# A change to a kernel

A Trainium2 kernel in Tile for eight cores. Each change is traced through the code before it is run; then its result is given, and at the end why.

## The inputs

From the reference program:

~~~python
D_MODEL = 1024
BATCH = 1
SEQ = 512
DEPTH = 2
CHUNK = 64
Q_BLOCK = 128
ROPE_THETA = 10000.0
EPS = 1e-6
NEG_INF = -1e30
A_HEADS = 8
A_KV_HEADS = 2
A_HEAD_DIM = 64
A_WINDOW = 128
A_WIN_CHUNKS = A_WINDOW // CHUNK
MLA_HEADS = 8
MLA_Q_RANK = 256
MLA_KV_RANK = 128
MLA_NOPE = 64
MLA_ROPE = 32
MLA_V = 64
FOX_HEADS = 8
FOX_HEAD_DIM = 64
N_BRANCH = 3
BRANCH_WIDTH = 512
P_HEADS = 8
P_NKEYS = 128
P_EXPERTS = P_NKEYS * P_NKEYS
P_DKEY = 128
P_HALF = P_DKEY // 2
P_TOPK = 16
P_TOKEN_BLOCK = 128
IN_SIZES = (A_HEADS * A_HEAD_DIM, A_KV_HEADS * A_HEAD_DIM, A_KV_HEADS * A_HEAD_DIM,
            MLA_Q_RANK, MLA_KV_RANK, MLA_ROPE,
            FOX_HEADS * FOX_HEAD_DIM, FOX_HEADS * FOX_HEAD_DIM, FOX_HEADS * FOX_HEAD_DIM, FOX_HEADS,
            N_BRANCH * D_MODEL)
IN_COLS = sum(IN_SIZES)
kernel_name = "hybrid_chunk_causal_swa_mla_fox_peer"
~~~

The reference program's inputs, by name, type and shape, before any split over the cores:

~~~text
x: bfloat16 [1, 512, 1024]
c: bfloat16 [1, 1024]
w_ada: bfloat16 [2, 1024, 6144]
b_ada: bfloat16 [2, 6144]
norm1_g: bfloat16 [2, 1024]
norm2_g: bfloat16 [2, 1024]
w_in: bfloat16 [2, 1024, 5800]
b_gate: bfloat16 [2, 3072]
b_forget: bfloat16 [2, 8]
swa_sink: bfloat16 [2, 8]
swa_qnorm: bfloat16 [2, 64]
swa_knorm: bfloat16 [2, 64]
mla_q_norm: bfloat16 [2, 256]
mla_w_q_up: bfloat16 [2, 256, 768]
mla_kv_norm: bfloat16 [2, 128]
mla_w_kv_up: bfloat16 [2, 128, 1024]
mla_qnorm: bfloat16 [2, 96]
mla_knorm: bfloat16 [2, 96]
fox_qnorm: bfloat16 [2, 64]
fox_knorm: bfloat16 [2, 64]
w_branch: bfloat16 [2, 3, 512, 1024]
w_out: bfloat16 [2, 1024, 1024]
peer_w_q: bfloat16 [2, 1024, 1024]
peer_sub_keys: bfloat16 [2, 2, 128, 64]
peer_u: bfloat16 [2, 16384, 1024]
peer_v: bfloat16 [2, 16384, 1024]
~~~

## The kernel

This version passes the check below. Parts that the changes do not touch are left out, as marked.

~~~python
import numpy as np
import ml_dtypes
import concourse.bass as bass
from concourse import mybir
A = mybir.AluOpType
AF = mybir.ActivationFunctionType
AX = mybir.AxisListType
BF = mybir.dt.bfloat16
F16 = mybir.dt.float16
F32 = mybir.dt.float32
U32 = mybir.dt.uint32
I32 = mybir.dt.int32
G8 = [list(range(8))]
CORES = ("core_a", "core_b", "hbm")
S = 512
NEG = -1e30
EPS = 1e-6
def input_shard_spec():
    return {
        "x": (None, None, CORES),
        "norm1_g": (None, CORES),
        "norm2_g": (None, CORES),
# ... lines 23 to 36 left out
    def rope(dim):
        inv = (10000.0 ** (-np.arange(0, dim, 2, dtype=np.float32) / dim)).astype(np.float32)
        ang = pos[:, None] * inv[None, :]
        cs, sn = np.cos(ang).astype(np.float32), np.sin(ang).astype(np.float32)
        c = np.concatenate([cs, cs], 1)
        s = np.concatenate([-sn, sn], 1)
        t = np.stack([c, s], 0).reshape(2, 4, 128, dim)
        return np.ascontiguousarray(t.transpose(2, 0, 1, 3))
# ... lines 45 to 64 left out
def kernel(tc, ins, outs):
    nc = tc.nc
    out = outs[0]
    V, SC, PE, GP, SY = nc.vector, nc.scalar, nc.tensor, nc.gpsimd, nc.sync
    pid = nc.sync.partition_id()
    hd = [nc.inline_tensor(v, name=k) for k, v in _consts().items()]
    dts = [F32, F16, BF, F32, F32]
    w_in = ins["w_in"]
    from contextlib import ExitStack
    with ExitStack() as root:
        P0 = root.enter_context(tc.sbuf_pool(name="p0", bufs=1))
        PS = root.enter_context(tc.psum_pool(name="ps", bufs=1))
        def pst(dt=F32, n=512, tag="m"):
            bufs = {"m": 6, "u": 2}[tag]
            return PS.tile([128, n], dt, name="ps_" + tag, tag=tag, bufs=bufs)
        def T(pool, name, shape, dt, bufs=1):
            return pool.tile(shape, dt, name=name, tag=name, bufs=bufs)
        cts = []
        for h, dt in zip(hd, dts):
            t = T(P0, "cst_" + str(len(cts)), list(h.shape), dt)
            SY.dma_start(out=t[:], in_=h[:, :])
            cts.append(t)
        c32, c16, cbf, cra, crb = cts
        id32, tri, ones32 = c32[:, 0:128], c32[:, 128:256], c32[:, 256:384]
        id16 = c16[:, 0:128]
        iotaX = c16[:, 128:1152].rearrange("p (j t) -> p j t", t=8)
        iotaA = c16[:, 1152:2176].rearrange("p (a k) -> p a k", a=16)
        idbf, onesbf = cbf[:, 0:128], cbf[:, 128:256]
        m_causal, m_chunk, m_swa = cbf[:, 256:384], cbf[:, 384:512], cbf[:, 512:768]
        ropea = cra[:].rearrange("p (c t d) -> p c t d", c=2, t=4)
        ropeb = crb[:].rearrange("p (c t d) -> p c t d", c=2, t=4)
        epst = T(P0, "epst", [128, 1], F32)
        V.memset(epst[:], EPS)
        def coll(dst, src, pat, kind="repeat"):
            with tc.collective(replica_groups=G8, shared_outs=[dst], sems=1) as cc:
                inc = cc.remote_dma_broadcast_einops(dst, src, remote_sem=cc.sems[0], **{kind: pat})
                cc.wait_inc(cc.sems[0], 16, acquire=[dst])
        def rsqrt(pool, name, ss, n, scale, parts=128):
            w = T(pool, name + "_nw", [128, 4, n], F32)
            x, y, t = w[0:parts, 0], w[0:parts, 1], w[0:parts, 2]
            V.tensor_scalar(x, ss, scale, EPS, A.mult, A.add)
            V.tensor_scalar(t.bitcast(U32), x.bitcast(U32), 1, None, A.logical_shift_right)
            V.tensor_scalar(y.bitcast(I32), t.bitcast(I32), -1.0, 1597463007.0, A.mult, A.add)
            for _ in range(2):
                V.scalar_tensor_tensor(t, x, -0.5, y, A.mult, A.mult)
                V.tensor_tensor(t, t, y, A.mult)
                V.scalar_tensor_tensor(y, t, 1.5, y, A.add, A.mult)
            return y
        rows = T(P0, "rows", [30, 128], BF)
        for l in range(2):
            SY.dma_start(out=rows[l * 6:(l + 1) * 6, :],
                         in_=ins["b_ada"][l, :].rearrange("(m d) -> m d", m=6)[:, bass.ds(pid * 128, 128)])
            SY.dma_start(out=rows[12 + l:13 + l, :], in_=ins["norm1_g"][l:l + 1, :])
            SY.dma_start(out=rows[14 + l:15 + l, :], in_=ins["norm2_g"][l:l + 1, :])
            SY.dma_start(out=rows[16 + 3 * l:19 + 3 * l, :],
                         in_=ins["b_gate"][l, :].rearrange("(m d) -> m d", m=3)[:, bass.ds(pid * 128, 128)])
        SY.dma_start(out=rows[22:30, :], in_=ins["c"][0, :].rearrange("(k d) -> k d", k=8))
        xin = T(P0, "xin", [128, 4, 128], BF)
        SY.dma_start(out=xin[:], in_=ins["x"][0].rearrange("(t p) d -> p t d", p=128))
        gcols = [("swa_qnorm", 64), ("fox_qnorm", 64), ("swa_knorm", 64), ("fox_knorm", 64),
                 ("mla_qnorm", 96), ("mla_knorm", 96), ("swa_sink", 1), ("b_forget", 1),
                 ("mla_q_norm", 256), ("mla_kv_norm", 128)]
        growt = T(P0, "grow", [1, 2, 834], BF)
        for l in range(2):
            o = 0
            for nme, n in gcols:
                SY.dma_start(out=growt[0:1, l, o:o + n], in_=ins[nme][l:l + 1, :])
                o += n
        keysn = T(P0, "keysn", [128, 2, 2, 64], BF)
        for l in range(2):
            SY.dma_start(out=keysn[:, l], in_=ins["peer_sub_keys"][l].rearrange("c k d -> k c d"))
        pt = pst(BF, 1024)
        PE.transpose(pt[:, 0:30], rows[:, :], idbf[0:30, 0:30])
        rowT = T(P0, "rowT", [128, 30], F32)
# ... lines 139 to 148 left out
        def ada(l, pool):
            pm = pst()
            for hf in range(2):
                w = T(pool, "un", [128, 8, 512], BF, bufs=4)
                for q in range(3):
                    m = hf * 3 + q
                    SY.dma_start(out=w[:, :, q * 128:(q + 1) * 128],
                                 in_=ins["w_ada"][l].rearrange("(k p) c -> p k c", p=128)[:, :, bass.ds(pid * 128 + m * 1024, 128)])
                    for k in range(8):
                        PE.matmul(pm[:, m * 2:m * 2 + 2], w[:, k, q * 128:(q + 1) * 128], chl[:, k, :],
                                  start=(k == 0), stop=(k == 7))
            md = T(P0, f"mod{l}", [128, 10], F32)
            pm3 = pm[:, 0:12].rearrange("p (m c) -> p m c", c=2)
            V.tensor_reduce(md[:, 0:6], pm3, axis=AX.X, op=A.add)
            V.tensor_tensor(md[:, 0:6], md[:, 0:6], rowT[:, l * 6:l * 6 + 6], A.add)
            for q, (sc, gr) in enumerate(((1, 12 + l), (4, 14 + l))):
                V.scalar_tensor_tensor(md[:, 6 + q:7 + q], md[:, sc:sc + 1], 1.0, rowT[:, gr:gr + 1], A.add, A.mult)
            V.tensor_scalar(md[:, 8:9], md[:, 2:3], 0.5, None, A.mult)
            return md
# ... lines 168 to 171 left out
        V.tensor_copy(xT[:], px[:, 0:512])
        gains = []
        keysT = []
        for l in range(2):
            gt = T(P0, f"gain{l}", [128, 834], F32)
            pg = pst()
            PE.matmul(pg[:, 0:512], onesbf[0:1, :], growt[0:1, l, 0:512], start=True, stop=True)
            pg2 = pst()
            PE.matmul(pg2[:, 0:322], onesbf[0:1, :], growt[0:1, l, 512:834], start=True, stop=True)
            SC.mul(gt[:, 0:128], pg[:, 0:128], 0.125)
            SC.copy(gt[:, 128:256], pg[:, 128:256])
            SC.mul(gt[:, 256:352], pg[:, 256:352], 96.0 ** -0.5)
            SC.copy(gt[:, 352:512], pg[:, 352:512])
            SC.copy(gt[:, 512:834], pg2[:, 0:322])
            gains.append(gt)
            kt_ = T(P0, f"keysT{l}", [128, 128], BF)
            pk = pst(BF, 1024)
            PE.transpose(pk[:, 0:128], keysn[:, l].rearrange("p c d -> p (c d)"), idbf)
            V.tensor_copy(kt_[:], pk[:, 0:128])
            keysT.append(kt_)
        def load_win(dst, l, c0, n):
            SY.dma_start(out=dst, in_=w_in[l].rearrange("(k p) c -> p k c", p=128)[:, :, bass.ds(c0, n)])
        def norm_stage(l, a, sh, hilo, hdst):
            with tc.sbuf_pool(name=f"nrm{l}{hilo}", bufs=1) as NP:
                sq = T(NP, "sq", [128, S], F32)
                SC.activation(sq[:], xT[:], AF.Square)
                pss = pst()
                for t in range(4):
                    PE.matmul(pss[:, t:t + 1], sq[:, t * 128:(t + 1) * 128], ones32[:, 0:1], start=True, stop=True)
                ssr = T(NP, "ssr", [128, 4], F32)
                V.tensor_copy(ssr[:], pss[:, 0:4])
                ssa = T(NP, "ssa", [128, 8, 4], F32)
                coll(ssa[:], ssr[:], "R p f -> S p R f")
                sst = T(NP, "sst", [128, 4], F32)
                V.tensor_reduce(sst[:], ssa[:].rearrange("p r f -> p f r"), axis=AX.X, op=A.add)
                r4 = rsqrt(NP, "r4", sst[:], 4, 1.0 / 1024)
                r = pst()
                for t in range(4):
                    PE.matmul(r[:, t * 128:(t + 1) * 128], r4[:, t:t + 1].broadcast_to([128, 128]), id32, start=True, stop=True)
                h = T(NP, "h", [128, S], F32)
                V.tensor_tensor(h[:], xT[:], r[:], A.mult)
                if hilo:
                    V.tensor_scalar(h[:], h[:], a, sh, A.mult, A.add)
                    SC.copy(hdst[:, 0, :], h[:])
                    V.tensor_tensor(hdst[:, 1, :], h[:], hdst[:, 0, :], A.subtract)
                else:
                    V.tensor_scalar(hdst[:, 0, :], h[:], a, sh, A.mult, A.add)
        def load_weights(l):
            wtl = T(P0, "w16", [128, 8, 1024], BF)
            wlat, wtok = wtl[:, :, 0:384], wtl[:, :, 384:801]
            SY.dma_start(out=wlat, in_=w_in[l].rearrange("(k p) c -> p k c", p=128)[:, :, 768:1152])
            load_win(wtok[:, :, 0:64], l, pid * 64, 64)
            load_win(wtok[:, :, 64:128], l, pid * 64 + 1184, 64)
            load_win(wtok[:, :, 128:192], l, (pid // 4) * 64 + 512, 64)
            load_win(wtok[:, :, 192:256], l, pid * 64 + 1696, 64)
            SY.dma_start(out=wtok[:, :, 256:288], in_=w_in[l].rearrange("(k p) c -> p k c", p=128)[:, :, 1152:1184])
            load_win(wtok[:, :, 288:289], l, pid + 2720, 1)
            load_win(wtok[:, :, 289:353], l, (pid // 4) * 64 + 640, 64)
            load_win(wtok[:, :, 353:417], l, pid * 64 + 2208, 64)
            wqup = T(P0, "wqup", [128, 2, 96], BF)
            SY.dma_start(out=wqup[:], in_=ins["mla_w_q_up"][l].rearrange("(k p) c -> p k c", p=128))
            wkvup = T(P0, "wkvup", [128, 128], BF)
            SY.dma_start(out=wkvup[:], in_=ins["mla_w_kv_up"][l])
            wgate = T(P0, "wgate", [128, 8, 384], BF)
            for i in range(3):
                load_win(wgate[:, :, i * 128:(i + 1) * 128], l, pid * 128 + 2728 + 1024 * i, 128)
            wb = T(P0, "wb", [64, 3, 8, 128], BF)
            for i in range(3):
                SY.dma_start(out=wb[:, i], in_=ins["w_branch"][l, i].rearrange("(r p) c -> p r c", p=64))
            wo = T(P0, "wo", [128, 8, 128], BF)
            SY.dma_start(out=wo[:], in_=ins["w_out"][l].rearrange("(k p) c -> p k c", p=128))
            return wlat, wtok, wqup, wkvup, wgate, wb, wo
        mods = [None, None]
        W = None
        for l in range(2):
            gt = gains[l]
            with ExitStack() as ph:
                PA = ph.enter_context(tc.sbuf_pool(name=f"pa{l}", bufs=1, reuse_waits="tile"))
                if l == 0:
                    mods[0] = ada(0, PA)
                    W = load_weights(0)
                wlat, wtok, wqup, wkvup, wgate, wb, wo = W
                md = mods[l]
                uT = T(P0, "uT", [128, 8, 2048], BF)
                uns = []
                for b in range(4):
                    un = T(PA, "un", [128, 4, 1024], BF, bufs=4)
                    SY.dma_start(out=un[:], in_=ins["peer_u"][l].rearrange("(b e p) d -> b p e d", b=4, p=128)[b])
                    uns.append(un)
                hsl = T(PA, "hsl", [128, 2, S], F16)
                norm_stage(l, md[:, 6:7], md[:, 0:1], True, hsl)
                hown = T(PA, "hown", [128, 8, 2, 64], F16)
                coll(hown[:], hsl[:].rearrange("p h (s t) -> p h s t", s=8), "R p h S t -> S p R h t", "rearrange")
                hall = T(PA, "hall", [128, 8, 2, S], F16)
                coll(hall[:], hsl[:], "R p h t -> S p R h t")
                gate = T(PA, "gate", [128, 3, S], F16)
                vtok = T(PA, "vtok", [128, 3, 4, 64], F16)
                with ExitStack() as ph1:
                    P1 = ph1.enter_context(tc.sbuf_pool(name=f"pa1{l}", bufs=1))
                    pl = pst()
                    for n_, (k, hl) in enumerate((k, hl) for k in range(8) for hl in range(2)):
                        PE.matmul(pl[0:64, 0:384], hown[:, k, hl, :], wlat[:, k, :], start=(n_ == 0), stop=(n_ == 15))
                    lat = T(P1, "lat", [64, 384], F32)
                    SC.copy(lat[:], pl[0:64, 0:384])
                    junk = T(P1, "junk", [64, 384], F32)
                    lss = T(P1, "lss", [64, 2], F32)
                    SC.activation(junk[:, 0:256], lat[:, 0:256], AF.Square, accum_out=lss[:, 0:1], scale=1.0 / 16)
                    SC.activation(junk[:, 256:384], lat[:, 256:384], AF.Square, accum_out=lss[:, 1:2], scale=128.0 ** -0.5)
# ... lines 280 to 298 left out
                        SC.copy(qkv[:, t], pp[:, 0:289])
                        SC.copy(vtok[:, 0, t], pp[:, 289:353])
                        SC.copy(vtok[:, 2, t], pp[:, 353:417])
                    fz = T(P1, "fz", [128, 4, 4], F32)
                    V.tensor_scalar(fz[:, 0], qkv[:, :, 288], gt[:, 449:450], None, A.add)
                    V.tensor_scalar(fz[:, 1], fz[:, 0], -1.0, None, A.mult)
                    V.tensor_tensor(fz[:, 1], fz[:, 1], fz[:, 0], A.min)
# ... lines 306 to 336 left out
                        V.tensor_tensor(t2[:, :, 0:32], x[:, :, 32:64], ropea[:, 1, :, 0:32], A.mult)
                        V.tensor_tensor(t2[:, :, 32:64], x[:, :, 0:32], ropea[:, 1, :, 32:64], A.mult)
                        V.tensor_tensor(x, t1, t2, A.add)
                    mq = T(P1, "mq", [128, 4, 2, 96], F32)
                    for t in range(4):
                        pq = pst()
                        n_ = 0
                        for c in range(2):
                            for hl in range(2):
                                PE.matmul(pq[:, 0:96], lall[:, hl * 3 + c, 2 * t:2 * t + 2, :], wqup[:, c, :], start=(n_ == 0), stop=(n_ == 3))
                                n_ += 1
                        for hl in range(2):
                            PE.matmul(pq[:, 96:224], lall[:, hl * 3 + 2, 2 * t:2 * t + 2, :], wkvup[:], start=(hl == 0), stop=(hl == 1))
                        SC.copy(mq[:, t, 0, :], pq[:, 0:96])
                        SC.copy(mq[:, t, 1, 0:64], pq[:, 96:160])
                        SC.copy(vtok[:, 1, t], pq[:, 160:224])
                    V.tensor_copy(mq[:, :, 1, 64:96], qkv[:, :, 256:288])
                    mqg = mq[:].rearrange("p t g d -> p (t g) d")
                    ms = T(P1, "ms", [128, 8, 96], F32)
                    SC.activation(ms[:], mqg, AF.Square)
                    mr = T(P1, "mr", [128, 8], F32)
                    V.tensor_reduce(mr[:], ms[:], axis=AX.X, op=A.add)
                    mr = rsqrt(P1, "mrn", mr[:], 8, 1.0 / 96)
                    V.tensor_tensor(mqg, mqg, mr.unsqueeze(2).broadcast_to([128, 8, 96]), A.mult)
                    V.tensor_tensor(mq[:].rearrange("p t g d -> p t (g d)"), mq[:].rearrange("p t g d -> p t (g d)"),
# ... lines 362 to 383 left out
                            nc.any.tensor_copy(z[0:dims[b], :], pz[0:dims[b], :])
                            lst.append(z)
                    osend = T(PA, "osend", [64, 3, S], F16)
                    items = [(b, t) for b in (0, 2, 1) for t in range(4)]
                    live = {}
                    pos = {}
                    def stage_a(b, t):
                        ps = pst()
                        D = dims[b]
                        qs = qT[b][0:D, t * 128:(t + 1) * 128]
                        k0 = max(0, t - 1) * 128 if b == 0 else 0
                        n = (t + 1) * 128 - k0
                        nn = n
                        PE.matmul(ps[:, 0:n], qs, kT[b][0:D, k0:k0 + n], start=True, stop=False)
                        if b == 0:
                            PE.matmul(ps[:, 0:n], idbf, m_swa[:, 256 - n:256], start=False, stop=True)
                            nn = n + 1
                            V.tensor_copy(ps[:, n:n + 1], gt[:, 448:449])
                        else:
                            PE.matmul(ps[:, n - 128:n], idbf, m_chunk if b == 1 else m_causal, start=False, stop=True)
                        st = T(P1, "st", [128, 3], F32, bufs=4)
                        V.tensor_reduce(st[:, 0:1], ps[:, 0:nn], axis=AX.X, op=A.max, negate=True)
                        pr = T(P1, "pr", [128, 516], F16, bufs=4)
                        SC.activation(pr[:, 0:nn], ps[:, 0:nn], AF.Exp, bias=st[:, 0:1], accum_out=st[:, 1:2])
                        V.reciprocal(st[:, 2:3], st[:, 1:2])
                        V.tensor_scalar(pr[:, 0:n], pr[:, 0:n], st[:, 2:3], None, A.mult)
                        live[b, t] = (pr, k0, n)
                    def stage_c(b, t):
                        pr, k0, n = live[b, t]
                        ptp = pst(F16, 1024)
                        for j in range(n // 128):
                            PE.transpose(ptp[:, j * 128:(j + 1) * 128], pr[:, j * 128:(j + 1) * 128], id16)
                        pT = T(P1, "pT", [128, 512], F16, bufs=4)
                        nc.any.tensor_copy(pT[:, 0:n], ptp[:, 0:n])
                        live[b, t] = (pT, k0, n)
                    def stage_d(b, t):
                        pT, k0, n = live.pop((b, t))
                        if t == 0:
                            pos[b] = pst()
                        po = pos[b]
                        for j in range(n // 128):
                            PE.matmul(po[0:64, t * 128:(t + 1) * 128], vtok[:, b, k0 // 128 + j, :], pT[:, j * 128:(j + 1) * 128],
                                      start=(j == 0), stop=(j == n // 128 - 1))
                        if t == 3:
                            nc.any.tensor_copy(osend[:, b, :], po[0:64, :])
                    for step in range(len(items) + 3):
                        if step < len(items):
                            stage_a(*items[step])
                        if 2 <= step < len(items) + 2:
                            stage_c(*items[step - 2])
                        if step >= 3:
                            stage_d(*items[step - 3])
                for i in range(3):
                    pg = pst(tag="u")
                    for k in range(8):
                        PE.matmul(pg[:], wgate[:, k, i * 128:(i + 1) * 128], hall[:, k, 0, :], start=(k == 0), stop=(k == 7))
                    SC.activation(gate[:, i], pg[:], AF.Tanh, scale=0.5, bias=rowT[:, 16 + 3 * l + i:17 + 3 * l + i])
                for i in range(16):
                    pu = pst(BF, 1024, "u")
                    for k in range(8):
                        PE.transpose(pu[:, k * 128:(k + 1) * 128], uns[i // 4][:, i % 4, k * 128:(k + 1) * 128], idbf)
                    nc.any.tensor_copy(uT[:, :, i * 128:(i + 1) * 128], pu[:].rearrange("p (k e) -> p k e", k=8))
                if l == 0:
                    mods[1] = ada(1, PA)
                wq = T(P0, "w16", [128, 8, 1024], BF)
                SY.dma_start(out=wq[:], in_=ins["peer_w_q"][l].rearrange("(k p) c -> p k c", p=128))
                with ExitStack() as ph2:
                    P2 = ph2.enter_context(tc.sbuf_pool(name=f"pa2{l}", bufs=1))
                    oall = T(P2, "oall", [64, 8, 3, S], F16)
                    coll(oall[:].rearrange("p r b t -> p r (b t)"), osend[:].rearrange("p b t -> p (b t)"), "R p f -> S p R f")
                    y = T(P2, "y", [128, 3, S], F32)
                    for i in range(3):
                        pb = pst()
                        for r in range(8):
                            PE.matmul(pb[:], wb[:, i, r, :], oall[:, r, i, :], start=(r == 0), stop=(r == 7))
                        V.scalar_tensor_tensor(y[:, i], gate[:, i], 1.0, pb[:], A.add, A.mult)
                    V.tensor_tensor(y[:, 0], y[:, 0], y[:, 1], A.add)
                    ys = T(P2, "ys", [128, S], F16)
                    V.tensor_tensor(ys[:], y[:, 0], y[:, 2], A.add)
                    yall = T(P2, "yall", [128, 8, S], F16)
                    coll(yall[:], ys[:], "R p f -> S p R f")
                    pm = pst()
                    for r in range(8):
                        PE.matmul(pm[:], wo[:, r, :], yall[:, r, :], start=(r == 0), stop=(r == 7))
                    V.scalar_tensor_tensor(xT[:], pm[:], md[:, 8:9], xT[:], A.mult, A.add)
            with ExitStack() as ph:
                PB = ph.enter_context(tc.sbuf_pool(name=f"pb{l}", bufs=1, reuse_waits="tile"))
                hs2 = T(PB, "hs2", [128, 1, S], F16)
                norm_stage(l, md[:, 7:8], md[:, 3:4], False, hs2)
                h2own = T(PB, "h2own", [128, 8, 64], F16)
                coll(h2own[:], hs2[:, 0].rearrange("p (s t) -> p s t", s=8), "R p S t -> S p R t", "rearrange")
                h2 = T(PB, "h2", [128, 8, S], F16)
                coll(h2[:], hs2[:, 0], "R p t -> S p R t")
                vt = T(PB, "vt", [128, 16, 1024], BF)
                GP.tensor_copy(vt[0:1, 0:16:4, 0:1], h2[0:1, 0:1, 0:4].rearrange("p a b -> p b a"))
                for b in range(4):
                    SY.dma_start(out=vt[:, b * 4:(b + 1) * 4], in_=ins["peer_v"][l].rearrange("(b e p) d -> b p e d", b=4, p=128)[b])
                ge = T(PB, "ge", [128, 16, S], F16)
                grecv = [T(PB, f"grecv{hh}", [128, 8, 16, 32], F16) for hh in range(2)]
                with ExitStack() as pbx:
# ... lines 484 to 498 left out
                        SC.copy(sc[:, c].rearrange("p b c -> p (b c)"), pz[:])
                    if l == 0:
                        W = load_weights(1)
                    sv = T(P1, "sv", [128, 2, 4, 16], F32)
                    si = T(P1, "si", [128, 2, 4, 16], U32)
                    six = T(P1, "six", [128, 2, 16, 4, 16], F16)
                    for c in range(2):
# ... lines 506 to 510 left out
                            V.match_replace(w_[:], sv[:, c, m, 0:8], s_, NEG)
                            V.max(sv[:, c, m, 8:16], w_[:])
                            V.max_index(si[:, c, m, 8:16], sv[:, c, m, 8:16], w_[:])
                        SC.copy(six[:, c], si[:, c].rearrange("p m a -> p a m").unsqueeze(3).broadcast_to([128, 16, 4, 16]))
                    cand = T(P1, "cand", [128, 4, 112], F32)
                    for m in range(4):
                        V.tensor_tensor(cand[:, m, 0:64].rearrange("p (a b) -> p a b", a=4),
# ... lines 518 to 569 left out
                    for hh in range(2):
                        gsend = T(P1, f"gsend{hh}", [128, 128, 32], F16)
                        for q in range(4):
                            t0 = hh * 32 + q * 8
                            oj = T(P1, "oj", [128, 128, 8], F16, bufs=2)
                            oi = T(P1, "oi", [128, 128, 8], F16, bufs=2)
                            def bc(c):
                                return kv[:, c, t0:t0 + 8].unsqueeze(1).broadcast_to([128, 128, 8])
                            V.tensor_tensor(oj[:], iotaX, bc(1), A.is_equal)
# ... lines 579 to 593 left out
                with ExitStack() as pbx:
                    P2 = pbx.enter_context(tc.sbuf_pool(name=f"pb2{l}", bufs=1, reuse_waits="tile"))
                    gev = ge[:].rearrange("p i (r h t) -> p i r h t", r=8, h=2)
                    xv = xT[:].rearrange("p (r h t) -> p r h t", r=8, h=2)
                    for hh in range(2):
# ... lines 599 to 603 left out
                        for d2 in range(4):
                            pv = pst()
                            for dd in range(2):
                                d = d2 * 2 + dd
                                for i in range(16):
                                    PE.matmul(pv[:, dd * 256:(dd + 1) * 256], vt[:, i, d * 128:(d + 1) * 128],
                                              at[:, i].rearrange("p r t -> p (r t)"), start=(i == 0), stop=(i == 15))
                            nc.any.tensor_copy(psd[:, d2 * 2:d2 * 2 + 2].rearrange("p d t -> p (d t)"), pv[:])
                        prc = T(P2, f"prc{hh}", [128, 8, 256], F16)
# ... lines 613 to 618 left out
        with tc.sbuf_pool(name="pout", bufs=1) as PO:
# ... lines 620 to 630 left out
~~~

## The check

Each version is built for the chip and then run in the instruction-level simulator with its race detector on. The run must end, and the outputs must be finite and agree with the reference within bounds. A version can fail by a data race, a semaphore race, a deadlock, NaN or inf, wrong values, a read of memory that it has not written, or a refusal by the build. The simulator fills memory that was never written with NaN and refuses most reads of bytes that still belong to an earlier tile. Tile gives a tile its slot at its first write; tiles of one tag take their slots in the order in which the code first writes them, while other ready work may be reordered; a deadlock over slots is found when the kernel is built.

## Change 1, to the kernel above

~~~diff
--- before.py
+++ after.py
@@ -79,26 +79,16 @@
             return PS.tile([128, n], dt, name="ps_" + tag, tag=tag, bufs=bufs)
         def T(pool, name, shape, dt, bufs=1):
             return pool.tile(shape, dt, name=name, tag=name, bufs=bufs)
-        cts = []
-        for h, dt in zip(hd, dts):
-            t = T(P0, "cst_" + str(len(cts)), list(h.shape), dt)
-            SY.dma_start(out=t[:], in_=h[:, :])
-            cts.append(t)
-        c32, c16, cbf, cra, crb = cts
-        id32, tri, ones32 = c32[:, 0:128], c32[:, 128:256], c32[:, 256:384]
-        id16 = c16[:, 0:128]
-        iotaX = c16[:, 128:1152].rearrange("p (j t) -> p j t", t=8)
-        iotaA = c16[:, 1152:2176].rearrange("p (a k) -> p a k", a=16)
-        idbf, onesbf = cbf[:, 0:128], cbf[:, 128:256]
-        m_causal, m_chunk, m_swa = cbf[:, 256:384], cbf[:, 384:512], cbf[:, 512:768]
-        ropea = cra[:].rearrange("p (c t d) -> p c t d", c=2, t=4)
-        ropeb = crb[:].rearrange("p (c t d) -> p c t d", c=2, t=4)
-        epst = T(P0, "epst", [128, 1], F32)
-        V.memset(epst[:], EPS)
         def coll(dst, src, pat, kind="repeat"):
             with tc.collective(replica_groups=G8, shared_outs=[dst], sems=1) as cc:
                 inc = cc.remote_dma_broadcast_einops(dst, src, remote_sem=cc.sems[0], **{kind: pat})
                 cc.wait_inc(cc.sems[0], 16, acquire=[dst])
+        def coll2(d0, s0, p0, d1, s1, p1):
+            with tc.collective(replica_groups=G8, shared_outs=[d0, d1], sems=2) as cc:
+                cc.remote_dma_broadcast_einops(d0, s0, remote_sem=cc.sems[0], rearrange=p0)
+                cc.remote_dma_broadcast_einops(d1, s1, remote_sem=cc.sems[1], repeat=p1)
+                cc.wait_inc(cc.sems[0], 16, acquire=[d0])
+                cc.wait_inc(cc.sems[1], 16, acquire=[d1])
         def rsqrt(pool, name, ss, n, scale, parts=128):
             w = T(pool, name + "_nw", [128, 4, n], F32)
             x, y, t = w[0:parts, 0], w[0:parts, 1], w[0:parts, 2]
@@ -110,29 +100,32 @@
                 V.tensor_tensor(t, t, y, A.mult)
                 V.scalar_tensor_tensor(y, t, 1.5, y, A.add, A.mult)
             return y
-        rows = T(P0, "rows", [30, 128], BF)
-        for l in range(2):
-            SY.dma_start(out=rows[l * 6:(l + 1) * 6, :],
-                         in_=ins["b_ada"][l, :].rearrange("(m d) -> m d", m=6)[:, bass.ds(pid * 128, 128)])
-            SY.dma_start(out=rows[12 + l:13 + l, :], in_=ins["norm1_g"][l:l + 1, :])
-            SY.dma_start(out=rows[14 + l:15 + l, :], in_=ins["norm2_g"][l:l + 1, :])
-            SY.dma_start(out=rows[16 + 3 * l:19 + 3 * l, :],
-                         in_=ins["b_gate"][l, :].rearrange("(m d) -> m d", m=3)[:, bass.ds(pid * 128, 128)])
-        SY.dma_start(out=rows[22:30, :], in_=ins["c"][0, :].rearrange("(k d) -> k d", k=8))
         xin = T(P0, "xin", [128, 4, 128], BF)
         SY.dma_start(out=xin[:], in_=ins["x"][0].rearrange("(t p) d -> p t d", p=128))
-        gcols = [("swa_qnorm", 64), ("fox_qnorm", 64), ("swa_knorm", 64), ("fox_knorm", 64),
-                 ("mla_qnorm", 96), ("mla_knorm", 96), ("swa_sink", 1), ("b_forget", 1),
-                 ("mla_q_norm", 256), ("mla_kv_norm", 128)]
-        growt = T(P0, "grow", [1, 2, 834], BF)
+        cts = [T(P0, "cst_" + str(i), list(h.shape), dt) for i, (h, dt) in enumerate(zip(hd, dts))]
+        for i in (2, 0):
+            SC.dma_start(out=cts[i][:], in_=hd[i][:, :])
+        rows = T(P0, "rows", [30, 128], BF)
+        SC.dma_start(out=rows[22:30, :], in_=ins["c"][0, :].rearrange("(k d) -> k d", k=8))
+        pid_a = nc.scalar.partition_id()
         for l in range(2):
-            o = 0
-            for nme, n in gcols:
-                SY.dma_start(out=growt[0:1, l, o:o + n], in_=ins[nme][l:l + 1, :])
-                o += n
-        keysn = T(P0, "keysn", [128, 2, 2, 64], BF)
-        for l in range(2):
-            SY.dma_start(out=keysn[:, l], in_=ins["peer_sub_keys"][l].rearrange("c k d -> k c d"))
+            SC.dma_start(out=rows[l * 6:(l + 1) * 6, :],
+                         in_=ins["b_ada"][l, :].rearrange("(m d) -> m d", m=6)[:, bass.ds(pid_a * 128, 128)])
+            SC.dma_start(out=rows[12 + l:13 + l, :], in_=ins["norm1_g"][l:l + 1, :])
+            SC.dma_start(out=rows[14 + l:15 + l, :], in_=ins["norm2_g"][l:l + 1, :])
+            SC.dma_start(out=rows[16 + 3 * l:19 + 3 * l, :],
+                         in_=ins["b_gate"][l, :].rearrange("(m d) -> m d", m=3)[:, bass.ds(pid_a * 128, 128)])
+        for i in (3, 4, 1):
+            SC.dma_start(out=cts[i][:], in_=hd[i][:, :])
+        c32, c16, cbf, cra, crb = cts
+        id32, tri, ones32 = c32[:, 0:128], c32[:, 128:256], c32[:, 256:384]
+        id16 = c16[:, 0:128]
+        iotaX = c16[:, 128:1152].rearrange("p (j t) -> p j t", t=8)
+        iotaA = c16[:, 1152:2176].rearrange("p (a k) -> p a k", a=16)
+        idbf, onesbf = cbf[:, 0:128], cbf[:, 128:256]
+        m_causal, m_chunk, m_swa = cbf[:, 256:384], cbf[:, 384:512], cbf[:, 512:768]
+        ropea = cra[:].rearrange("p (c t d) -> p c t d", c=2, t=4)
+        ropeb = crb[:].rearrange("p (c t d) -> p c t d", c=2, t=4)
         pt = pst(BF, 1024)
         PE.transpose(pt[:, 0:30], rows[:, :], idbf[0:30, 0:30])
         rowT = T(P0, "rowT", [128, 30], F32)
@@ -149,7 +142,7 @@
         def ada(l, pool):
             pm = pst()
             for hf in range(2):
-                w = T(pool, "un", [128, 8, 512], BF, bufs=4)
+                w = T(P0, "un", [128, 8, 512], BF, bufs=4)
                 for q in range(3):
                     m = hf * 3 + q
                     SY.dma_start(out=w[:, :, q * 128:(q + 1) * 128],
@@ -172,23 +165,36 @@
         V.tensor_copy(xT[:], px[:, 0:512])
         gains = []
         keysT = []
-        for l in range(2):
-            gt = T(P0, f"gain{l}", [128, 834], F32)
-            pg = pst()
-            PE.matmul(pg[:, 0:512], onesbf[0:1, :], growt[0:1, l, 0:512], start=True, stop=True)
-            pg2 = pst()
-            PE.matmul(pg2[:, 0:322], onesbf[0:1, :], growt[0:1, l, 512:834], start=True, stop=True)
-            SC.mul(gt[:, 0:128], pg[:, 0:128], 0.125)
-            SC.copy(gt[:, 128:256], pg[:, 128:256])
-            SC.mul(gt[:, 256:352], pg[:, 256:352], 96.0 ** -0.5)
-            SC.copy(gt[:, 352:512], pg[:, 352:512])
-            SC.copy(gt[:, 512:834], pg2[:, 0:322])
-            gains.append(gt)
-            kt_ = T(P0, f"keysT{l}", [128, 128], BF)
-            pk = pst(BF, 1024)
-            PE.transpose(pk[:, 0:128], keysn[:, l].rearrange("p c d -> p (c d)"), idbf)
-            V.tensor_copy(kt_[:], pk[:, 0:128])
-            keysT.append(kt_)
+        def load_gains(pool):
+            gcols = [("swa_qnorm", 64), ("fox_qnorm", 64), ("swa_knorm", 64), ("fox_knorm", 64),
+                     ("mla_qnorm", 96), ("mla_knorm", 96), ("swa_sink", 1), ("b_forget", 1),
+                     ("mla_q_norm", 256), ("mla_kv_norm", 128)]
+            growt = T(pool, "grow", [1, 2, 834], BF)
+            for l in range(2):
+                o = 0
+                for nme, n in gcols:
+                    SY.dma_start(out=growt[0:1, l, o:o + n], in_=ins[nme][l:l + 1, :])
+                    o += n
+            keysn = T(pool, "keysn", [128, 2, 2, 64], BF)
+            for l in range(2):
+                SY.dma_start(out=keysn[:, l], in_=ins["peer_sub_keys"][l].rearrange("c k d -> k c d"))
+            for l in range(2):
+                gt = T(P0, f"gain{l}", [128, 834], F32)
+                pg = pst()
+                PE.matmul(pg[:, 0:512], onesbf[0:1, :], growt[0:1, l, 0:512], start=True, stop=True)
+                pg2 = pst()
+                PE.matmul(pg2[:, 0:322], onesbf[0:1, :], growt[0:1, l, 512:834], start=True, stop=True)
+                SC.mul(gt[:, 0:128], pg[:, 0:128], 0.125)
+                SC.copy(gt[:, 128:256], pg[:, 128:256])
+                SC.mul(gt[:, 256:352], pg[:, 256:352], 96.0 ** -0.5)
+                SC.copy(gt[:, 352:512], pg[:, 352:512])
+                SC.copy(gt[:, 512:834], pg2[:, 0:322])
+                gains.append(gt)
+                kt_ = T(P0, f"keysT{l}", [128, 128], BF)
+                pk = pst(BF, 1024)
+                PE.transpose(pk[:, 0:128], keysn[:, l].rearrange("p c d -> p (c d)"), idbf)
+                V.tensor_copy(kt_[:], pk[:, 0:128])
+                keysT.append(kt_)
         def load_win(dst, l, c0, n):
             SY.dma_start(out=dst, in_=w_in[l].rearrange("(k p) c -> p k c", p=128)[:, :, bass.ds(c0, n)])
         def norm_stage(l, a, sh, hilo, hdst):
@@ -232,6 +238,9 @@
             SY.dma_start(out=wqup[:], in_=ins["mla_w_q_up"][l].rearrange("(k p) c -> p k c", p=128))
             wkvup = T(P0, "wkvup", [128, 128], BF)
             SY.dma_start(out=wkvup[:], in_=ins["mla_w_kv_up"][l])
+            if l == 0:
+                with tc.sbuf_pool(name="gl", bufs=1) as GLP:
+                    load_gains(GLP)
             wgate = T(P0, "wgate", [128, 8, 384], BF)
             for i in range(3):
                 load_win(wgate[:, :, i * 128:(i + 1) * 128], l, pid * 128 + 2728 + 1024 * i, 128)
@@ -241,30 +250,57 @@
             wo = T(P0, "wo", [128, 8, 128], BF)
             SY.dma_start(out=wo[:], in_=ins["w_out"][l].rearrange("(k p) c -> p k c", p=128))
             return wlat, wtok, wqup, wkvup, wgate, wb, wo
+        def load_u(l):
+            us = []
+            for b in range(4):
+                un = T(P0, "un", [128, 4, 1024], BF, bufs=4)
+                for e in range(2):
+                    SY.dma_start(out=un[:, 2 * e:2 * e + 2], in_=ins["peer_u"][l].rearrange("(b e p) d -> b p e d", b=8, p=128)[2 * b + e])
+                us.append(un)
+            return us
         mods = [None, None]
         W = None
         for l in range(2):
-            gt = gains[l]
             with ExitStack() as ph:
                 PA = ph.enter_context(tc.sbuf_pool(name=f"pa{l}", bufs=1, reuse_waits="tile"))
                 if l == 0:
                     mods[0] = ada(0, PA)
                     W = load_weights(0)
+                else:
+                    uns = uns_next
                 wlat, wtok, wqup, wkvup, wgate, wb, wo = W
+                gt = gains[l]
                 md = mods[l]
                 uT = T(P0, "uT", [128, 8, 2048], BF)
-                uns = []
-                for b in range(4):
-                    un = T(PA, "un", [128, 4, 1024], BF, bufs=4)
-                    SY.dma_start(out=un[:], in_=ins["peer_u"][l].rearrange("(b e p) d -> b p e d", b=4, p=128)[b])
-                    uns.append(un)
+                if l == 0:
+                    uns = load_u(0)
                 hsl = T(PA, "hsl", [128, 2, S], F16)
                 norm_stage(l, md[:, 6:7], md[:, 0:1], True, hsl)
                 hown = T(PA, "hown", [128, 8, 2, 64], F16)
-                coll(hown[:], hsl[:].rearrange("p h (s t) -> p h s t", s=8), "R p h S t -> S p R h t", "rearrange")
                 hall = T(PA, "hall", [128, 8, 2, S], F16)
-                coll(hall[:], hsl[:], "R p h t -> S p R h t")
+                coll2(hown[:], hsl[:].rearrange("p h (s t) -> p h s t", s=8), "R p h S t -> S p R h t",
+                      hall[:], hsl[:], "R p h t -> S p R h t")
                 gate = T(PA, "gate", [128, 3, S], F16)
+                y = T(PA, "y", [128, 2, S], F32)
+                oalls = []
+                def gate_mm(i):
+                    pg = pst(tag="u")
+                    for k in range(8):
+                        last = PE.matmul(pg[:], wgate[:, k, i * 128:(i + 1) * 128], hall[:, k, 0, :], start=(k == 0), stop=(k == 7))
+                    SC.activation(gate[:, i], pg[:], AF.Tanh, scale=0.5, bias=rowT[:, 16 + 3 * l + i:17 + 3 * l + i])
+                    return last
+                def branch(i):
+                    pb = pst()
+                    for r in range(8):
+                        last = PE.matmul(pb[:], wb[:, i, r, :], oalls[i][:, r, :], start=(r == 0), stop=(r == 7))
+                    V.scalar_tensor_tensor(y[:, int(i > 0)], gate[:, i], 1.0, pb[:], A.add, A.mult)
+                    return last
+                def u_transposes(i0, i1):
+                    for i in range(i0, i1):
+                        pu = pst(BF, 1024, "u")
+                        for k in range(8):
+                            PE.transpose(pu[:, k * 128:(k + 1) * 128], uns[i // 4][:, i % 4, k * 128:(k + 1) * 128], idbf)
+                        nc.any.tensor_copy(uT[:, :, i * 128:(i + 1) * 128], pu[:].rearrange("p (k e) -> p k e", k=8))
                 vtok = T(PA, "vtok", [128, 3, 4, 64], F16)
                 with ExitStack() as ph1:
                     P1 = ph1.enter_context(tc.sbuf_pool(name=f"pa1{l}", bufs=1))
@@ -273,7 +309,7 @@
                         PE.matmul(pl[0:64, 0:384], hown[:, k, hl, :], wlat[:, k, :], start=(n_ == 0), stop=(n_ == 15))
                     lat = T(P1, "lat", [64, 384], F32)
                     SC.copy(lat[:], pl[0:64, 0:384])
-                    junk = T(P1, "junk", [64, 384], F32)
+                    junk = T(P1, "sqt", [128, 4, 4, 64], F32)[0:64].rearrange("p a b c -> p (a b c)")
                     lss = T(P1, "lss", [64, 2], F32)
                     SC.activation(junk[:, 0:256], lat[:, 0:256], AF.Square, accum_out=lss[:, 0:1], scale=1.0 / 16)
                     SC.activation(junk[:, 256:384], lat[:, 256:384], AF.Square, accum_out=lss[:, 1:2], scale=128.0 ** -0.5)
@@ -299,6 +335,19 @@
                         SC.copy(qkv[:, t], pp[:, 0:289])
                         SC.copy(vtok[:, 0, t], pp[:, 289:353])
                         SC.copy(vtok[:, 2, t], pp[:, 353:417])
+                    mq = T(P1, "mq", [128, 4, 2, 96], F32)
+                    for t in range(4):
+                        pq = pst()
+                        n_ = 0
+                        for c in range(2):
+                            for hl in range(2):
+                                PE.matmul(pq[:, 0:96], lall[:, hl * 3 + c, 2 * t:2 * t + 2, :], wqup[:, c, :], start=(n_ == 0), stop=(n_ == 3))
+                                n_ += 1
+                        for hl in range(2):
+                            PE.matmul(pq[:, 96:224], lall[:, hl * 3 + 2, 2 * t:2 * t + 2, :], wkvup[:], start=(hl == 0), stop=(hl == 1))
+                        SC.copy(mq[:, t, 0, :], pq[:, 0:96])
+                        SC.copy(mq[:, t, 1, 0:64], pq[:, 96:160])
+                        SC.copy(vtok[:, 1, t], pq[:, 160:224])
                     fz = T(P1, "fz", [128, 4, 4], F32)
                     V.tensor_scalar(fz[:, 0], qkv[:, :, 288], gt[:, 449:450], None, A.add)
                     V.tensor_scalar(fz[:, 1], fz[:, 0], -1.0, None, A.mult)
@@ -337,25 +386,12 @@
                         V.tensor_tensor(t2[:, :, 0:32], x[:, :, 32:64], ropea[:, 1, :, 0:32], A.mult)
                         V.tensor_tensor(t2[:, :, 32:64], x[:, :, 0:32], ropea[:, 1, :, 32:64], A.mult)
                         V.tensor_tensor(x, t1, t2, A.add)
-                    mq = T(P1, "mq", [128, 4, 2, 96], F32)
-                    for t in range(4):
-                        pq = pst()
-                        n_ = 0
-                        for c in range(2):
-                            for hl in range(2):
-                                PE.matmul(pq[:, 0:96], lall[:, hl * 3 + c, 2 * t:2 * t + 2, :], wqup[:, c, :], start=(n_ == 0), stop=(n_ == 3))
-                                n_ += 1
-                        for hl in range(2):
-                            PE.matmul(pq[:, 96:224], lall[:, hl * 3 + 2, 2 * t:2 * t + 2, :], wkvup[:], start=(hl == 0), stop=(hl == 1))
-                        SC.copy(mq[:, t, 0, :], pq[:, 0:96])
-                        SC.copy(mq[:, t, 1, 0:64], pq[:, 96:160])
-                        SC.copy(vtok[:, 1, t], pq[:, 160:224])
                     V.tensor_copy(mq[:, :, 1, 64:96], qkv[:, :, 256:288])
                     mqg = mq[:].rearrange("p t g d -> p (t g) d")
-                    ms = T(P1, "ms", [128, 8, 96], F32)
-                    SC.activation(ms[:], mqg, AF.Square)
+                    ms = T(P1, "sqt", [128, 4, 4, 64], F32)[:].rearrange("p a b c -> p (a b c)")[:, 0:768].rearrange("p (g d) -> p g d", d=96)
+                    SC.activation(ms, mqg, AF.Square)
                     mr = T(P1, "mr", [128, 8], F32)
-                    V.tensor_reduce(mr[:], ms[:], axis=AX.X, op=A.add)
+                    V.tensor_reduce(mr[:], ms, axis=AX.X, op=A.add)
                     mr = rsqrt(P1, "mrn", mr[:], 8, 1.0 / 96)
                     V.tensor_tensor(mqg, mqg, mr.unsqueeze(2).broadcast_to([128, 8, 96]), A.mult)
                     V.tensor_tensor(mq[:].rearrange("p t g d -> p t (g d)"), mq[:].rearrange("p t g d -> p t (g d)"),
@@ -384,6 +420,8 @@
                             nc.any.tensor_copy(z[0:dims[b], :], pz[0:dims[b], :])
                             lst.append(z)
                     osend = T(PA, "osend", [64, 3, S], F16)
+                    for b in range(3):
+                        oalls.append(None)
                     items = [(b, t) for b in (0, 2, 1) for t in range(4)]
                     live = {}
                     pos = {}
@@ -394,7 +432,7 @@
                         k0 = max(0, t - 1) * 128 if b == 0 else 0
                         n = (t + 1) * 128 - k0
                         nn = n
-                        PE.matmul(ps[:, 0:n], qs, kT[b][0:D, k0:k0 + n], start=True, stop=False)
+                        first = PE.matmul(ps[:, 0:n], qs, kT[b][0:D, k0:k0 + n], start=True, stop=False)
                         if b == 0:
                             PE.matmul(ps[:, 0:n], idbf, m_swa[:, 256 - n:256], start=False, stop=True)
                             nn = n + 1
@@ -403,11 +441,12 @@
                             PE.matmul(ps[:, n - 128:n], idbf, m_chunk if b == 1 else m_causal, start=False, stop=True)
                         st = T(P1, "st", [128, 3], F32, bufs=4)
                         V.tensor_reduce(st[:, 0:1], ps[:, 0:nn], axis=AX.X, op=A.max, negate=True)
-                        pr = T(P1, "pr", [128, 516], F16, bufs=4)
+                        pr = T(P1, "pr", [128, 516], F16, bufs=3)
                         SC.activation(pr[:, 0:nn], ps[:, 0:nn], AF.Exp, bias=st[:, 0:1], accum_out=st[:, 1:2])
                         V.reciprocal(st[:, 2:3], st[:, 1:2])
                         V.tensor_scalar(pr[:, 0:n], pr[:, 0:n], st[:, 2:3], None, A.mult)
                         live[b, t] = (pr, k0, n)
+                        return first
                     def stage_c(b, t):
                         pr, k0, n = live[b, t]
                         ptp = pst(F16, 1024)
@@ -426,58 +465,54 @@
                                       start=(j == 0), stop=(j == n // 128 - 1))
                         if t == 3:
                             nc.any.tensor_copy(osend[:, b, :], po[0:64, :])
+                            oalls[b] = T(PA, "oall", [64, 8, S], F16, bufs=2)
+                            coll(oalls[b][:], osend[:, b, :], "R p f -> S p R f")
                     for step in range(len(items) + 3):
                         if step < len(items):
-                            stage_a(*items[step])
+                            anchor = stage_a(*items[step])
                         if 2 <= step < len(items) + 2:
                             stage_c(*items[step - 2])
                         if step >= 3:
                             stage_d(*items[step - 3])
-                for i in range(3):
-                    pg = pst(tag="u")
-                    for k in range(8):
-                        PE.matmul(pg[:], wgate[:, k, i * 128:(i + 1) * 128], hall[:, k, 0, :], start=(k == 0), stop=(k == 7))
-                    SC.activation(gate[:, i], pg[:], AF.Tanh, scale=0.5, bias=rowT[:, 16 + 3 * l + i:17 + 3 * l + i])
-                for i in range(16):
-                    pu = pst(BF, 1024, "u")
-                    for k in range(8):
-                        PE.transpose(pu[:, k * 128:(k + 1) * 128], uns[i // 4][:, i % 4, k * 128:(k + 1) * 128], idbf)
-                    nc.any.tensor_copy(uT[:, :, i * 128:(i + 1) * 128], pu[:].rearrange("p (k e) -> p k e", k=8))
-                if l == 0:
-                    mods[1] = ada(1, PA)
+                        if step in (2, 4, 6):
+                            with tc.issue_after(anchor.ins):
+                                gate_mm((0, 2, 1)[step // 2 - 1])
                 wq = T(P0, "w16", [128, 8, 1024], BF)
                 SY.dma_start(out=wq[:], in_=ins["peer_w_q"][l].rearrange("(k p) c -> p k c", p=128))
                 with ExitStack() as ph2:
                     P2 = ph2.enter_context(tc.sbuf_pool(name=f"pa2{l}", bufs=1))
-                    oall = T(P2, "oall", [64, 8, 3, S], F16)
-                    coll(oall[:].rearrange("p r b t -> p r (b t)"), osend[:].rearrange("p b t -> p (b t)"), "R p f -> S p R f")
-                    y = T(P2, "y", [128, 3, S], F32)
-                    for i in range(3):
-                        pb = pst()
-                        for r in range(8):
-                            PE.matmul(pb[:], wb[:, i, r, :], oall[:, r, i, :], start=(r == 0), stop=(r == 7))
-                        V.scalar_tensor_tensor(y[:, i], gate[:, i], 1.0, pb[:], A.add, A.mult)
+                    with tc.issue_after(anchor.ins):
+                        branch(0)
+                        branch(2)
+                        u_transposes(0, 6)
                     V.tensor_tensor(y[:, 0], y[:, 0], y[:, 1], A.add)
+                    bl = branch(1)
                     ys = T(P2, "ys", [128, S], F16)
-                    V.tensor_tensor(ys[:], y[:, 0], y[:, 2], A.add)
+                    V.tensor_tensor(ys[:], y[:, 0], y[:, 1], A.add)
+                    with tc.issue_after(bl.ins):
+                        u_transposes(6, 11)
                     yall = T(P2, "yall", [128, 8, S], F16)
                     coll(yall[:], ys[:], "R p f -> S p R f")
                     pm = pst()
                     for r in range(8):
-                        PE.matmul(pm[:], wo[:, r, :], yall[:, r, :], start=(r == 0), stop=(r == 7))
+                        bl = PE.matmul(pm[:], wo[:, r, :], yall[:, r, :], start=(r == 0), stop=(r == 7))
+                    with tc.issue_after(bl.ins):
+                        u_transposes(11, 16)
+                    if l == 0:
+                        mods[1] = ada(1, PA)
                     V.scalar_tensor_tensor(xT[:], pm[:], md[:, 8:9], xT[:], A.mult, A.add)
             with ExitStack() as ph:
                 PB = ph.enter_context(tc.sbuf_pool(name=f"pb{l}", bufs=1, reuse_waits="tile"))
                 hs2 = T(PB, "hs2", [128, 1, S], F16)
                 norm_stage(l, md[:, 7:8], md[:, 3:4], False, hs2)
                 h2own = T(PB, "h2own", [128, 8, 64], F16)
-                coll(h2own[:], hs2[:, 0].rearrange("p (s t) -> p s t", s=8), "R p S t -> S p R t", "rearrange")
                 h2 = T(PB, "h2", [128, 8, S], F16)
-                coll(h2[:], hs2[:, 0], "R p t -> S p R t")
+                coll2(h2own[:], hs2[:, 0].rearrange("p (s t) -> p s t", s=8), "R p S t -> S p R t",
+                      h2[:], hs2[:, 0], "R p t -> S p R t")
                 vt = T(PB, "vt", [128, 16, 1024], BF)
-                GP.tensor_copy(vt[0:1, 0:16:4, 0:1], h2[0:1, 0:1, 0:4].rearrange("p a b -> p b a"))
-                for b in range(4):
-                    SY.dma_start(out=vt[:, b * 4:(b + 1) * 4], in_=ins["peer_v"][l].rearrange("(b e p) d -> b p e d", b=4, p=128)[b])
+                GP.tensor_copy(vt[0:1, 0:16:2, 0:1], h2[0:1, 0:1, 0:8].rearrange("p a b -> p b a"))
+                for b in range(8):
+                    SY.dma_start(out=vt[:, b * 2:(b + 1) * 2], in_=ins["peer_v"][l].rearrange("(b e p) d -> b p e d", b=8, p=128)[b])
                 ge = T(PB, "ge", [128, 16, S], F16)
                 grecv = [T(PB, f"grecv{hh}", [128, 8, 16, 32], F16) for hh in range(2)]
                 with ExitStack() as pbx:
@@ -499,6 +534,7 @@
                         SC.copy(sc[:, c].rearrange("p b c -> p (b c)"), pz[:])
                     if l == 0:
                         W = load_weights(1)
+                        uns_next = load_u(1)
                     sv = T(P1, "sv", [128, 2, 4, 16], F32)
                     si = T(P1, "si", [128, 2, 4, 16], U32)
                     six = T(P1, "six", [128, 2, 16, 4, 16], F16)
@@ -511,7 +547,7 @@
                             V.match_replace(w_[:], sv[:, c, m, 0:8], s_, NEG)
                             V.max(sv[:, c, m, 8:16], w_[:])
                             V.max_index(si[:, c, m, 8:16], sv[:, c, m, 8:16], w_[:])
-                        SC.copy(six[:, c], si[:, c].rearrange("p m a -> p a m").unsqueeze(3).broadcast_to([128, 16, 4, 16]))
+                        GP.tensor_copy(six[:, c], si[:, c].rearrange("p m a -> p a m").unsqueeze(3).broadcast_to([128, 16, 4, 16]))
                     cand = T(P1, "cand", [128, 4, 112], F32)
                     for m in range(4):
                         V.tensor_tensor(cand[:, m, 0:64].rearrange("p (a b) -> p a b", a=4),
~~~

### Trace

1. Hunks in order.
 - Constants move to `SC.dma_start`; `epst` is dropped; `coll2` is added (two semaphores, two shared outputs).
 - `rows` is loaded on the ACT queue with `pid_a`; `growt` and `keysn` leave P0.
 - `ada` takes `w` from P0, tag `un`, bufs=4, instead of the PA pool.
 - `load_gains` is called inside `load_weights(0)` with pool `gl`.
 - `load_u` fills `un` from P0, and `gt = gains[l]` moves down.
 - `hown` and `hall` go through `coll2`; `y` `[128,2,S]` is in PA; `gate_mm`, `branch` and `u_transposes` are defined.
 - `junk` and `ms` share tag `sqt`; the `mq` block moves up; `pr` goes to bufs=3.
 - `oall` becomes three tiles in PA, bufs=2, one collective per branch.
 - `issue_after` orders gate matmuls, branches and transposes; `ada(1)` moves late.
 - Phase B: `coll2`, `vt` in eight DMAs, `uns_next = load_u(1)`, and `six` copied by GpSimd.

2. Constants and rows. Is any tile read before it is written? `cts[2]` and `cts[0]` are loaded, then all of `rows` (0:12, 12:16, 16:22, 22:30 make 30 rows), then 3, 4 and 1. The transpose of `rows` and its `idbf` come afterwards in code. No printed line uses `epst`, since `rsqrt` takes the literal `EPS`. Lines 139 to 148 are left out.

3. Gains. `gains` is appended for both layers inside `load_weights(0)`, and `gt = gains[l]` now follows it. `keysT` is filled in the same call. In `gl`, `growt` is written by the twenty row DMAs (64·4+96·2+1+1+256+128 = 834 columns) before the two matmuls read 0:512 and 512:834. All columns are covered.

4. `coll2`. Could one wait be met by the other's increments? `remote_sem=cc.sems[0]` goes with `wait_inc(cc.sems[0], 16, acquire=[d0])`, and `sems[1]` goes with `d1`. The semaphores are separate, so neither broadcast fills the other's count.

5. Slots of `un`. First writes in code order: `ada(0)` w0→slot 0, w1→1; `load_u(0)` u0→2, u1→3, u2→0, u3→1; `ada(1)` w0→2, w1→3; `load_u(1)` takes 0, 1, 2, 3. u2 waits for the `ada(0)` matmuls. `ada(1)` w0 needs `u_transposes` 0 to 3, and w1 needs 4 to 7. These follow the anchor and `branch(1)`, and neither needs `mods[1]`. `load_u(1)` needs transposes 8 to 15 and the `ada(1)` matmuls, all earlier in code. No ring forms. `b=8` with index `2*b+e` and two row groups per DMA gives the same row placement as `b=4` with four.

6. `oall`, bufs=2. Allocation order is b=0, 2, 1. The third tile, at step 14 (`stage_d(1,3)`), needs the slot of `oalls[0]`, whose only reader is `branch(0)`, written later in code. Does this lock? `branch(0)` needs `oalls[0]` (landed), `gate[:,0]` (step 2), `wb`, and one `m` slot, and is placed after the step-11 anchor on PE. Earlier `m` tiles include `pos[1]`, which the copy into `osend[:, 1, :]` frees without touching `oalls[1]`. Since other ready work may be reordered, `branch(0)` can run first, releasing slot 0 for the collective. No cycle.

7. `y` with two planes. `branch(0)` writes plane 0, `branch(2)` plane 1, the add folds plane 1 into 0, `branch(1)` overwrites plane 1 (`int(i > 0)` = 1), and `ys` sums both. The sum is y0+y2+y1. The overwrite after the add is a tracked write-after-read.

8. PSUM tag `u`: three gate tiles, then sixteen transposes over two slots, each freed by its activation or copy. Anchors are earlier PE instructions in every block, so the added edges point backwards. Tag `m` in `ph2`: pb, pb, pb, pm, then the `ada(1)` pm; six slots suffice.

9. `six` on GpSimd: SBUF to SBUF, U32 to F16. No PSUM operand, so the access rule of the Trainium skill's GPSIMD page holds. The Vector writes of `si` are tracked.

10. Space. Moving `un` (4 × 8192 = 32768 bytes) from PA to P0 keeps it alive during phase B, where it was absent before. Does phase B still fit? The Trainium skill's SBUF page gives about 208 KiB usable per partition, 212992 bytes. P0, from printed sizes:
 - constants from their slices: 1536 + 4352 + 1536 + 2048 + 1024 = 10496;
 - `rows` 256, `xin` 1024, `rowT` 120, mods 80; `xT` 2048 and `chl` 32 taken from their use: 3560;
 - gains 6672, `keysT` 512: 7184;
 - `w16` 16384, `wqup` 384, `wkvup` 256, `wgate` 6144, `wb` 6144, `wo` 2048: 31360;
 - `uT` 32768, `un` 32768.
 The sum is 118136.

11. PB: `hs2` 1024, `h2own` 1024, `h2` 8192, `vt` 32768, `ge` 16384, two `grecv` 16384: 75776. P0 and PB together make 193912, leaving 19080.

12. Phase B's P1, printed tiles only: `sv` 512, `si` 512, `six` 4096, `cand` 1792, `gsend0` and `gsend1` 8192 each, `oj` and `oi` 2 × 2048 each (8192). That is 31488, against 19080 free: 225400 in all, 12408 over. Unseen tiles such as `sc` and `kv` only add. Before the change the same sum is 225400 − 32768 + 3336 + 512 + 4 = 196484, which leaves room for the unseen tiles.

13. Could distinct tags share bytes over time? By the slot rule, tiles of one tag share `bufs` slots, while `gsend0`, `six` and `oj` are different tags of one pool. The diff itself folds `junk` and `ms` into `sqt`, which only helps if tags are separate. The line that opens P1 and lines 518 to 569 are left out; a second pool bound to the name P1 is not shown. Even so, `gsend` and `oj`/`oi` alone are 24576 against 19080. No printed line in phase B gives space back.

14. Phase A for comparison: P0 118136 plus PA (`hsl` 2048, `hown` 2048, `hall` 16384, `gate` 3072, `y` 4096, `vtok` 1536, `osend` 3072, `oall` 16384 = 48640) makes 166776, leaving 46216 for its P1, whose total is partly unseen. `pr` at three slots is safe there: step s writes `pr` s while `stage_c` at step s reads s−2, so three are live and the fourth waits for a transpose that depends on nothing later.

15. Weighing. Slots, semaphores, values and first reads close on the printed lines. The space of phase B does not: `T(P0, "un", ...)` holds 32 KiB beside `vt`, `ge`, `grecv`, `uT` and `gsend`. That failure is independent of schedule and comes at build, before any run. The remaining doubt is whether the allocator or an unseen pool boundary lets dead tags of phase B share bytes. The forecast is a refusal for lack of SBUF space.

Verdict before the run: the build refuses it (chance of passing: 36 in 100).

### Result

The version was refused by the build.

~~~text
ValueError: Not enough space for pool "pb10" with 44.03125 kb per partition, max_allocated=0 in MemoryType.SB. There was 18.3125 kb per partition left
Pool allocated at kernel.py:519
~~~

## Trying a fix

Step 12 found this fault. The refused pool `pb10` needs 45088 bytes (44.03125 KiB), with 18752 left (18.3125 KiB): 26336 too few. `T(P0, "un", ...)` holds 32768 bytes through phase B. Returning both `un` allocations to `PA` frees them; the prefetch `uns_next` cannot fit.

~~~diff
--- before.py
+++ after.py
@@ -143,5 +143,5 @@
             pm = pst()
             for hf in range(2):
-                w = T(P0, "un", [128, 8, 512], BF, bufs=4)
+                w = T(pool, "un", [128, 8, 512], BF, bufs=4)
                 for q in range(3):
                     m = hf * 3 + q
@@ -251,8 +251,8 @@
             SY.dma_start(out=wo[:], in_=ins["w_out"][l].rearrange("(k p) c -> p k c", p=128))
             return wlat, wtok, wqup, wkvup, wgate, wb, wo
-        def load_u(l):
+        def load_u(l, pool):
             us = []
             for b in range(4):
-                un = T(P0, "un", [128, 4, 1024], BF, bufs=4)
+                un = T(pool, "un", [128, 4, 1024], BF, bufs=4)
                 for e in range(2):
                     SY.dma_start(out=un[:, 2 * e:2 * e + 2], in_=ins["peer_u"][l].rearrange("(b e p) d -> b p e d", b=8, p=128)[2 * b + e])
@@ -268,5 +268,5 @@
                     W = load_weights(0)
                 else:
-                    uns = uns_next
+                    uns = load_u(1, PA)
                 wlat, wtok, wqup, wkvup, wgate, wb, wo = W
                 gt = gains[l]
@@ -274,5 +274,5 @@
                 uT = T(P0, "uT", [128, 8, 2048], BF)
                 if l == 0:
-                    uns = load_u(0)
+                    uns = load_u(0, PA)
                 hsl = T(PA, "hsl", [128, 2, S], F16)
                 norm_stage(l, md[:, 6:7], md[:, 0:1], True, hsl)
@@ -535,5 +535,4 @@
                     if l == 0:
                         W = load_weights(1)
-                        uns_next = load_u(1)
                     sv = T(P1, "sv", [128, 2, 4, 16], F32)
                     si = T(P1, "si", [128, 2, 4, 16], U32)
~~~

With `un` out of P0, `pb10` has 18752 + 32768 = 51520 bytes for its 45088, leaving 6432. Phase A keeps its total, because the bytes only move from P0 to `PA`. Layer 0 keeps its `un` slot order, and layer 1 loads at the start of `PA`, after the tiles whose bytes it takes. The size of `pb20` and a fault hidden behind the refusal remain the risks. Chance of passing: 80 in 100.

The patched version passed the check.

The run confirms that phase B fits once `un` is back in `PA`, and that no second fault hid behind the refusal; the patched version was not run on a chip. The patch cures the fault. It gives up `uns_next`, the load of layer 1's `peer_u` during phase B; as before the change, that load waits for the tiles whose bytes it takes in `PA`. The run gives no size for `pb20` and does not test 6432 spare bytes as a figure. Both `un` allocations are mended.

## Why change 1 failed

A pool must fit whole in what is left per partition when it opens; this comes from the message. Before the change, `PA` held `un` and closed before phase B opened `PB` and its inner pools. In exchange for 32768 bytes, P0 gave back only 3336 + 512 + 4 = 3852 (`grow`, `keysn`, `epst`), a net growth of 28916.

On a chip. The build refuses this version, so no program exists and nothing reaches a chip.

The trace in hindsight. Steps 10 to 12 decided it, with the right cause, and the patched version bears them out. Recounted, 118136, 75776 and 31488 all hold. The estimated 19080 free is 328 bytes above the message's 18752, and the pool's 45088 exceeds the printed 31488 by 13600 bytes, as step 12 allowed for with its unseen tiles.

One statement is false. Step 13: "No printed line in phase B gives space back". The `with tc.sbuf_pool(name=f"nrm{l}{hilo}", bufs=1) as NP:` block in `norm_stage` closes and frees its tiles, and the first `with ExitStack() as pbx:` block closes before the second opens `P2`. The tiles of `NP` were not in the sum, and `P1` closes only after all its tiles are used, so the sum of step 12 stands.

Steps 10 and 13 leaned on left-out lines for `xT`, `chl` and the opening of P1. The result settles step 13's doubt: one pool asks for 44.03125 kb.

To carry over. When a tag moves from a phase's pool to one open for the whole kernel, add its full bytes (`bufs` times the tile) to every other phase, and check that the pools open together there still fit.
